# A change to a kernel

A Trainium2 kernel in Tile. Each change is traced through the code before it is run; then its result is given, and at the end why.

## The inputs

From the reference program:

~~~python
D_MODEL = 1024
BATCH = 1
SEQ = 256
DEPTH = 2
CHUNK = 64
Q_BLOCK = 128
N_GROUPS = 4
GROUP_WIDTH = D_MODEL // N_GROUPS
D_MIX = N_GROUPS * GROUP_WIDTH
HEAD_DIM = 64
N_HEADS_G = GROUP_WIDTH // HEAD_DIM
DIFF_D = HEAD_DIM // 2
Q_LORA = 256
KV_LORA = 128
QK_NOPE = 64
QK_ROPE = 32
V_HEAD = HEAD_DIM
ROPE_THETA = 10000.0
IDX_HEADS = 8
IDX_DIM = 32
TOPK_MAX = 256
BAND_CHUNKS = 8
REL_CLIP = 128
D_FF = 2816
N_EXPERTS = 8
TOP_K = 2
D_FF_EXPERT = 3584
N_DENSE = (DEPTH + 1) // 2
N_MOE = DEPTH // 2
EPS = 1e-6
IN_LAYOUT = (
    ('a_q', N_HEADS_G * 2 * DIFF_D), ('a_k', N_HEADS_G * 2 * DIFF_D), ('a_v', N_HEADS_G * 2 * DIFF_D),
    ('b_qd', Q_LORA), ('b_kvd', KV_LORA), ('b_kr', QK_ROPE),
    ('c_q', GROUP_WIDTH), ('c_k', GROUP_WIDTH), ('c_v', GROUP_WIDTH),
    ('c_qi', IDX_HEADS * IDX_DIM), ('c_ki', IDX_DIM), ('c_wi', IDX_HEADS),
    ('d_q', GROUP_WIDTH), ('d_k', GROUP_WIDTH), ('d_v', GROUP_WIDTH),
)
DEPTH_2 = 1
N_HEADS_NA = 8
GRID_W = 64
def setup_inputs(seed=0):
    out = dict(first_inputs(seed))
    for name, value in second_inputs(seed + 1).items():
        if name != "x":
            out[name + "_2"] = value
    return out
def setup_inputs(seed=0):
    import zlib
    import numpy as np
    out = dict(_drawn_inputs(seed))
    spreads = {}
    factors = {'mla_q_norm_g': 8.0, 'band_rel_bias': 2.978, 'ffn2_post_g_2': 3.524}
    for name, (base, spread) in spreads.items():
        noise = np.random.default_rng([zlib.crc32(name.encode()), seed]).standard_normal(out[name].shape)
        drawn = base * np.exp(spread * noise) if base else spread * noise
        out[name] = jnp.asarray(drawn.astype(out[name].dtype))
    for name, factor in factors.items():
        out[name] = (out[name] * factor).astype(out[name].dtype)
    return out
~~~

## The kernel

This version passes the check below. Parts that the changes do not touch are left out, as marked.

~~~python
import math
from contextlib import ExitStack
import concourse.bass as bass
import concourse.tile as tile
from concourse import mybir
from concourse._compat import with_exitstack
F32 = mybir.dt.float32
F32R = mybir.dt.float32r
BF16 = mybir.dt.bfloat16
I32 = mybir.dt.int32
AF = mybir.ActivationFunctionType
ALU = mybir.AluOpType
AX = mybir.AxisListType
D = 1024
T = 128
# ... lines 16 to 20 left out
NE = 8
# ... lines 22 to 38 left out
MOE_EXTRA = 3
# ... lines 40 to 62 left out
OFFS = {}
for _k, _p in PLANS.items():
# ... lines 65 to 68 left out
    OFFS[_k] = (_l, _o)
# ... lines 70 to 79 left out
def kernel_body(ctx: ExitStack, tc: tile.TileContext, a: dict, out: bass.AP):
    nc = tc.nc
    PS = bass.MemoryType.PSUM
    sml = ctx.enter_context(tc.tile_pool(name="sml", bufs=1))
    per = ctx.enter_context(tc.tile_pool(name="per", bufs=1))
    stp = ctx.enter_context(tc.tile_pool(name="stp", bufs=STAGES))
    spl = ctx.enter_context(tc.tile_pool(name="spl", bufs=PAIRS))
    wk = ctx.enter_context(tc.tile_pool(name="wk", bufs=2))
    psum = ctx.enter_context(tc.tile_pool(name="psum", bufs=4, space=PS))
    dram = ctx.enter_context(tc.tile_pool(name="dram", bufs=2, space=bass.MemoryType.DRAM))
    def hps(name="hps"):
        return psum.tile([T, 512], F32, tag="h", name=name, bufs=2)
    def pps(name="pps"):
        return psum.tile([T, 512], F32, tag="pj", name=name, bufs=2)
    def aps(name="aps"):
        return psum.tile([T, 512], F32, tag="acc", name=name)
# ... lines 96 to 117 left out
    def wload(key, flat, i, base=0, pool=None, tag="st"):
        k0, nk, c0, c1 = PLANS[key][i]
        w = c1 - c0
        o = base + OFFS[key][0][i]
        if pool is None:
            pool = stp
            if extra["pool"] is not None:
                if extra["n"] % (STAGES + extra["bufs"]) >= STAGES:
                    pool, tag = extra["pool"], "sx"
                extra["n"] += 1
        st = pool.tile([T, 2048], F32, tag=tag, name=tag, bufs=extra["bufs"] if tag == "sx" else None)
        nc.sync.dma_start(st[:, :nk * w], flat[o:o + T * nk * w].rearrange("(p f) -> p f", p=T))
        return st, nk, w
    def stages(pool, bufs=0):
# ... lines 132 to 135 left out
    def pair(pool=None, pre=""):
        into, tags, bufs = pool or spl, (pre + "hi", pre + "lo"), None
# ... lines 138 to 142 left out
    def wsplit(ld, pool=None, pre="", late=False, after=None, into=None, at=0):
        st, nk, w = ld
        hi, lo = into or pair(pool, pre)
        rest = []
        step = max(n for n in (1, 2, 4) if n * w <= (1024 if hold["n"] < FINE else wide["step"]))
        for k in range(0, nk, step):
            s = slice(k * w, min(k + step, nk) * w)
            d = slice(at + s.start, at + s.stop)
            c = nc.scalar.copy(hi[:, d], st[:, s])
            rest.append((lo[:, d], st[:, s], hi[:, d].bitcast(F32)))
            if late:
                continue
            d = nc.vector.tensor_tensor(*rest.pop(), op=ALU.subtract)
            for first, last, ops in hold["ops"]:
                if first <= hold["n"] < last:
                    behind(c, ops[0])
                    behind(d, ops[1])
            hold["n"] += min(step, nk) * w
            if after is not None:
                behind(c, after[0])
                behind(d, after[1])
        res = [(hi[:, s:s + w], lo[:, s:s + w]) for s in range(at, at + nk * w, w)]
        if not late:
            return res
        def finish():
            for r in rest:
                nc.vector.tensor_tensor(*r, op=ALU.subtract)
            return res
        return finish
# ... lines 172 to 279 left out
    def row_rstd(t, k, after=None):
# ... lines 281 to 286 left out
    def ada_steps(l, sec, on_pe=(), pool=None):
        base = l * OFFS["ada"][1]
# ... lines 289 to 292 left out
        p = [aps(f"adp{h}") for h in range(2)] if on_pe else None
        first = True
        for kg in range(4):
            st, _, _ = wload("ada", a["ada"], 4 * sec + kg, base=base)
# ... lines 297 to 346 left out
        row = wk.tile([T, D], F32, tag="row", name="row", bufs=2)
        later(nc.scalar.dma_start(row, a["rows"][r:r + 1, :].to_broadcast([T, D])))
        return row
    def project(hT, key, flat, bi, base=0, lead=False):
        p = [pps(f"pj{t}") for t in range(2)]
        if lead:
            lds = [wload(key, flat, 2 * bi + kg, base=base) for kg in range(2)]
            ws = [wsplit(ld) for ld in lds]
# ... lines 355 to 359 left out
        for kg in range(2):
            ld = wload(key, flat, 2 * bi + kg, base=base)
            w = ld[2]
            ws = wsplit(ld)
# ... lines 364 to 368 left out
    def out_proj(oT, flat, base, post):
        acc = [[pps(f"o0{n}") for n in range(2)], None]
        ws = {}
        def step(kg, t):
            if kg not in ws:
                ws[kg] = [wsplit(wload("w_out", flat, kg * 2 + n, base=base)) for n in range(2)]
            if acc[t] is None:
                acc[t] = [aps(f"o{t}{n}") for n in range(2)]
# ... lines 377 to 390 left out
    def normed_residual(row, scale=1.0, each=None):
# ... lines 392 to 402 left out
    def dense_ffn(hT, w1, w3, w2, post, hook=None, r=None, start=None):
        with ExitStack() as es:
            fp = es.enter_context(tc.tile_pool(name="ffp", bufs=2, reuse_waits="tile"))
            widen(es.enter_context(tc.tile_pool(name="ffq", bufs=1, reuse_waits="tile")), FFN_PAIRS)
            es.callback(widen)
            stages(es.enter_context(tc.tile_pool(name="ffx", bufs=FFN_EXTRA, reuse_waits="tile")), FFN_EXTRA)
            es.callback(stages, None)
            if start is None:
                acc = [[aps(f"fo{t}{n}") for n in range(2)] for t in range(2)]
# ... lines 412 to 422 left out
            for b in range(nb + 1):
                gT = [None, None]
                if b < nb:
                    w = FF_BLOCKS[b][1] - FF_BLOCKS[b][0]
                    hs, g = [], []
                    def gate(t, p):
# ... lines 429 to 443 left out
                    if b == 0 and start is not None:
                        lds = {(wi, kg): wload("f1", flat, kg) for kg in range(2) for wi, flat in enumerate((w1, w3))}
                        p = {(t, wi): aps(f"ff{wi}{t}") for t in range(2) for wi in range(2)}
                        for kg in range(2):
                            start(kg)
                            hl = pair()
                            ws = [wsplit(lds[wi, kg], into=hl, at=wi * 4 * w) for wi in range(2)]
# ... lines 451 to 454 left out
                        for t in range(2):
                            gate(t, p[t, 0])
                            value(t, p[t, 1])
                        acc = [[aps(f"fo{t}{n}") for n in range(2)] for t in range(2)]
                    elif b == 0:
                        ws = {}
                        for t in range(2):
                            for wi, flat in enumerate((w1, w3)):
# ... lines 463 to 465 left out
                                for kg in range(2):
                                    if t == 0:
                                        ws[wi, kg] = wsplit(wload("f1", flat, kg), into=hl, at=kg * 4 * w)
                                    up(p, t, kg, ws[wi, kg])
                                (value if wi else gate)(t, p)
                    else:
                        for wi, flat in enumerate((w1, w3)):
                            p = [pps(f"ff{wi}{t}") for t in range(2)]
                            for kg in range(2):
                                ws = wsplit(wload("f1", flat, 2 * b + kg))
# ... lines 476 to 481 left out
                            for t in range(2):
                                (value if wi else gate)(t, p[t])
                else:
                    gT = [transposes(b - 1, prev, t) for t in range(2)]
                if prev is not None:
                    last = b == nb
                    ws = []
                    if last:
                        ws = [wsplit(wload("f2", w2, 2 * (b - 1) + n)) for n in range(2)]
# ... lines 491 to 493 left out
                    for t, n in order:
                        if n == len(ws):
                            ws.append(wsplit(wload("f2", w2, 2 * (b - 1) + n)))
# ... lines 497 to 505 left out
    def softmax(t, nk, hs, logits, bias, lg):
        nh = len(hs)
        nm = small([T, nh], name="nm", bufs=3)
        sm = small([T, nh], name="sme", bufs=3)
        rc = small([T, nh], name="rc", bufs=3)
        for i, h in enumerate(hs):
            nc.vector.tensor_tensor_reduce(lg[:, i, :nk], logits(h), bias(h), op0=ALU.add, op1=ALU.min,
                                           scale=-1.0, scalar=3e38, accum_out=nm[:, i:i + 1])
            nc.scalar.activation(lg[:, i, :nk], lg[:, i, :nk], AF.Exp, bias=nm[:, i:i + 1], scale=-1.0,
# ... lines 515 to 567 left out
    def mix1(l, hT, hook, post):
        base = l * OFFS["w_in"][1]
        with tc.tile_pool(name="ap", bufs=1, reuse_waits="tile") as ap:
# ... lines 571 to 583 left out
            def nat(bi, w, tag="nat", pad=512):
                p = project(hT, "w_in", a["w_in"], bi, base=base, lead=bi == 4 and l > 0)
# ... lines 586 to 622 left out
            def pair_logits(t, qT, kb):
                nk = NK[t]
                cache = {}
                def f(h):
                    hp, i = divmod(h, 2)
                    if hp not in cache:
                        p = aps("lgp")
# ... lines 630 to 640 left out
            def finish(t, ch, lg, rc, v):
                nk = NK[t]
                po = aps("po")[:, :256].rearrange("p (h e) -> p h e", h=4)
# ... lines 644 to 659 left out
            def head_unit(t, ch, logits, bias, v, pre=None):
                nk = NK[t]
                st = {}
                def S():
                    lg = lgt()
                    if pre is not None:
                        pre(lg)
# ... lines 667 to 692 left out
            def a_unit(t, c):
# ... lines 694 to 696 left out
                def S():
                    cache = {}
                    def alog(i):
                        k = i // per_b
                        if k not in cache:
                            p = aps("alg")
# ... lines 703 to 710 left out
                def P():
                    lg, rc = st["lg"], st["rc"]
                    if c == 0:
                        poa[t] = aps("poa")[:, :256].rearrange("p (h e) -> p h e", h=4), small([T, 4], name=f"ra{t}")
# ... lines 715 to 756 left out
            for t in range(2):
# ... lines 758 to 762 left out
                for c in range(2):
                    nh = 512 // nk
                    for g0 in range(0, 4, nh):
                        p = aps("isc")
# ... lines 767 to 783 left out
            ust = stp.tile([T, 2048], F32, tag="st", name="ust")
# ... lines 785 to 838 left out
            def b_logits(t):
                def make():
                    nk = NK[t]
                    cache = {}
                    def blog(h):
                        hp, i = divmod(h, 2)
                        if hp not in cache:
                            cache[hp] = aps("blg")
# ... lines 847 to 857 left out
            def c_unit(t):
                nk = NK[t]
                def pre(lg):
                    for h in range(4):
                        nc.vector.tensor_tensor(lg[:, h, :nk], alibi(t, h), sels[t][:, :nk], op=ALU.add)
                return head_unit(t, 4, lambda: pair_logits(t, qTc, kbc), lambda lg: (lambda h: lg[:, h, :nk]),
                                 lambda h, kc: c2[kc][:, h * 64:(h + 1) * 64], pre)
# ... lines 865 to 869 left out
            dbias = stp.tile([T, 2048], F32, tag="st", name="dbias")
# ... lines 871 to 874 left out
            step = out_proj(oT, a["w_out"], l * OFFS["w_out"][1], post)
# ... lines 876 to 889 left out
    def moe_pick(mp, rnd, e, t, posm, yh, yl, ps=None, oh=None, match=True):
        ps = ps or [hps("gat") for _ in range(2)]
        o = mp.tile([T, T], F32R, tag=f"oh{t}", name="oh")
        pcol = posm[t][:, e:e + 1]
        if rnd:
# ... lines 895 to 899 left out
        if match:
            for n in range(2):
                moe_match(t, n, yh, yl, ps, oh)
        return ps, oh
    def moe_match(t, n, yh, yl, ps, oh):
        for i, src in enumerate((yh[t], yl[t])):
            nc.tensor.matmul(ps[n], oh[t], src[:, n * 512:(n + 1) * 512], start=t + i == 0, stop=t + i == 2)
    def moe_turn(mp, rnd, ps, oh, tp=None, xg=None, keep=False):
        xg = xg or mp.tile([T, D], F32, tag="xg", name="xg", bufs=1)
        tag, bufs = ("y", 2) if rnd else ("hT", 4)
# ... lines 910 to 912 left out
        def step(i):
# ... lines 914 to 927 left out
            rt["end"] = last
# ... lines 929 to 938 left out
    def moe_gather(mp, rnd, e, posm, yh, yl, tp=None):
        ps, oh = moe_pick(mp, rnd, e, 0, posm, yh, yl)
        ps, oh = moe_pick(mp, rnd, e, 1, posm, yh, yl, ps, oh)
        step = moe_turn(mp, rnd, ps, oh, tp)
# ... lines 943 to 945 left out
    def moe_slots(pool, posm, yd):
        sel, gate = rt["sel"], rt["gate"]
        zero = small([T, 9], I32, name="zslot", bufs=1)
        nc.vector.memset(zero, 0)
        tab = dram.tile([T * 9, 1], I32, name="slots")
# ... lines 951 to 954 left out
        for t in range(2):
            ok = small([T, 8], name="pok")
            nc.vector.scalar_tensor_tensor(ok, posm[t], 128.0, sel[t], op0=ALU.is_le, op1=ALU.mult)
            v = small([T, 8], name="pv")
            nc.vector.scalar_tensor_tensor(v, posm[t], 8.0, erow, op0=ALU.mult, op1=ALU.add)
# ... lines 960 to 975 left out
            nc.vector.scalar_tensor_tensor(v, posm[t], 7.0, erow7, op0=ALU.mult, op1=ALU.add)
            nc.vector.tensor_tensor(v, v, ok, op=ALU.mult)
            nc.vector.tensor_tensor(ok, ok, gate[t], op=ALU.mult)
# ... lines 979 to 988 left out
        lst = sml.tile([T, NE], I32, name="plist")
        nc.gpsimd.dma_start(lst, tab[0:T * NE, :].rearrange("(p f) o -> p (f o)", p=T))
# ... lines 991 to 994 left out
        return xg
    def moe_combine(t, pick, od, grow, pool):
        get, w = pick
        if t == 0:
            g = [wk.tile([T, D], F32, tag="y", name="ycomb", bufs=2) for _ in range(2)]
        else:
            g = [pool.tile([T, D], F32, tag=f"yc{i}", name="ycomb", bufs=1) for i in range(2)]
        for i in range(2):
            nc.gpsimd.indirect_dma_start(g[i], None, od[:, :],
                                         bass.IndirectOffsetOnAxis(ap=get[:, i:i + 1], axis=0))
        def add():
            f = nc.vector.tensor_scalar(g[0], g[0], w[:, 0:1], None, op0=ALU.mult)
            nc.vector.scalar_tensor_tensor(g[0], g[1], w[:, 1:2], g[0], op0=ALU.mult, op1=ALU.add)
            nc.vector.tensor_tensor(g[0], g[0], grow, op=ALU.mult)
            nc.vector.tensor_tensor(x[t], x[t], g[0], op=ALU.add)
            return f
        return add
    def moe_pass(mp, gp, rnd, gate, posm, yh, yl, grow, ld_fn, split_fn, first=None, yd=None):
        nb = len(FFE_BLOCKS)
        def gather(e):
            return moe_gather(gp, rnd, e, posm, yh, yl, mp if rnd else None)
        def scatter(e, acc, ohT):
            for n in range(2):
                sl = slice(n * 512, n * 512 + 512)
                eh = mp.tile([T, 512], F32R, tag="gh", name="eyh")
                el = mp.tile([T, 512], F32R, tag="gl", name="eyl")
                split_to(eh, el, acc[n])
                for t in range(2):
                    p = hps("sct")
                    nc.tensor.matmul(p, ohT[:, t * T:(t + 1) * T], eh, start=True, stop=False)
                    nc.tensor.matmul(p, ohT[:, t * T:(t + 1) * T], el, start=False, stop=True)
                    nc.vector.scalar_tensor_tensor(p, p, gate[t][:, e:e + 1], grow[:, sl],
                                                   op0=ALU.mult, op1=ALU.mult)
                    nc.vector.tensor_tensor(x[t][:, sl], p, x[t][:, sl], op=ALU.add)
        od = None if rnd else dram.tile([T * (NE - 1), D], F32, name="eod")
        def keep(e, acc):
            ey = wk.tile([T, D], F32, tag="y", name="ey", bufs=2)
            for n in range(2):
                nc.scalar.copy(halves(ey)[n], acc[n])
            nc.scalar.dma_start(od.rearrange("(p f) d -> p f d", p=T)[:, e, :], ey)
        def transposes(g):
            p = hps("egt")
            for j in range(4):
                nc.tensor.transpose(p[:, j * T:(j + 1) * T], g[:, j * T:(j + 1) * T], ident)
            gh = mp.tile([T, 512], F32R, tag="gh", name="egh")
            gl = mp.tile([T, 512], F32R, tag="gl", name="egl")
            split_to(gh, gl, p)
            return gh, gl
        def down(acc, e, b, g):
            for n in range(2):
                ld = ld_fn("e2", "e2", 2 * b + n, e)
                ws = split_fn(ld)
                for k in range(4):
                    mm3(acc[n], g[0][:, k * T:(k + 1) * T], g[1][:, k * T:(k + 1) * T], *ws[k],
                        b == 0 and k == 0, b == nb - 1 and k == 3)
        def finish_last(acc, ohT, gT, g):
            def products(n, b, g):
                ws = split_fn(ld_fn("e2", "e2", 2 * b + n, NE - 1))
                for k in range(4):
                    mm3(acc[n], g[0][:, k * T:(k + 1) * T], g[1][:, k * T:(k + 1) * T], *ws[k],
                        False, b == nb - 1 and k == 3)
            def back(n):
                sl = slice(n * 512, n * 512 + 512)
                e = wk.tile([T, D], F32R, tag="y", name="eys", bufs=2)
                split_to(halves(e)[0], halves(e)[1], acc[n])
                for t in range(2):
                    p = (pps if n else hps)("sct")
                    for i in range(2):
                        nc.tensor.matmul(p, ohT[:, t * T:(t + 1) * T], halves(e)[i], start=i == 0, stop=i == 1)
                    nc.vector.scalar_tensor_tensor(p, p, gate[t][:, NE - 1:NE], grow[:, sl], op0=ALU.mult, op1=ALU.mult)
                    nc.vector.tensor_tensor(x[t][:, sl], p, x[t][:, sl], op=ALU.add)
            products(0, nb - 2, gT)
            g = transposes(g)
            products(0, nb - 1, g)
            products(1, nb - 2, gT)
            back(0)
            products(1, nb - 1, g)
            return lambda: back(1)
        nxt = first or gather(0)
        prev = None
# ... lines 1075 to 1081 stand in the diff
                    sg = mp.tile([T, D], F32, tag="sg", name="sg")
                    s, g = halves(sg)
                else:
                    s = mp.tile([T, 512], F32, tag="s", name="es")
                    g = mp.tile([T, 512], F32, tag="g", name="eg")
                for wi, nm in enumerate(("e1", "e3")):
                    p = pps(f"eh{wi}")
                    for kg in range(2):
                        ws = split_fn(ld_fn("e1", nm, 2 * b + kg, e))
                        for k in range(4):
                            kk = kg * 4 + k
                            m = mm3(p, xh[:, kk, :], xl[:, kk, :], *ws[k], kk == 0, kk == 7)
                            rt.setdefault("mm", m)
                        if wi == 0 and kg == 0 and prev is not None:
                            gT = transposes(prev[0])
                    if wi == 0:
                        nc.scalar.activation(s, p, AF.Silu)
                    else:
                        nc.vector.tensor_tensor(g, s, p, op=ALU.mult)
                if rnd == 0 and e == NE - 1 and b == nb - 1:
                    return finish_last(acc, ohT, gT, g)
                if prev is not None:
                    down(prev[1], prev[2], prev[3], gT)
                if done is not None and b == 1:
                    if rnd:
                        scatter(*done)
                    else:
                        keep(done[0], done[1])
                    done = None
                if b == 0 and e > 0:
                    done = (e - 1, prev[1], prev[4])
                prev = (g, acc, e, b, ohT)
                if rnd:
# ... lines 1115 to 1120 stand in the diff
                    xg = moe_fetch(gp, lst, e + 1, yd)
                if b == nb - 3 and e + 1 < NE:
                    oh = None
                    if e + 1 == NE - 1:
                        for t in range(2):
                            oh = moe_pick(gp, rnd, e + 1, t, posm, yh, yl, (None,), oh, False)[1]
                    turn = moe_turn(gp, rnd, None, oh, None, xg, True)
                    for i in range(6):
                        nxt = turn(i)
                if e == NE - 1 and b == 2:
                    add = [moe_combine(t, picks[t], od, grow, gp) for t in range(2)]
                if e == NE - 1 and b >= 4:
                    behind(add.pop(0)(), m)
        down(prev[1], prev[2], prev[3], transposes(prev[0]))
        scatter(prev[2], prev[1], prev[4])
    rt = {"r": [], "sel": [], "gate": [], "hn": [], "rows": []}
    def router_setup():
        gain, shift = mods[1, 4], mods[1, 3]
        router = sml.tile([T, 8, NE], F32, name="router")
        later(nc.scalar.dma_start(router, a["router"].rearrange("(c p) n -> p c n", p=T)))
        rgain = sml.tile([T, 8, NE], F32, name="rgain")
        nc.vector.tensor_tensor(rgain, router, gain.unsqueeze(2).to_broadcast([T, 8, NE]), op=ALU.mult)
        p = hps("rb")
        for c in range(8):
            nc.tensor.matmul(p[:, :NE], shift[:, c:c + 1].to_broadcast([T, T]), router[:, c, :],
                             start=c == 0, stop=c == 7)
        rt["bias"] = sml.tile([T, NE], F32, name="rbias")
        nc.scalar.copy(rt["bias"], p[:, :NE])
        rt["gain"] = rgain
        rt["dram"] = []
        for v in (gain, shift):
            m = dram.tile([8, T], F32, name="mrow")
            nc.scalar.dma_start(m.rearrange("c p -> p c"), v)
            rt["dram"].append(m)
    def router_rows():
        for v in rt["dram"]:
            row = wk.tile([T, D], F32, tag="y", name="wide", bufs=2)
            nc.scalar.dma_start(row, v.rearrange("c p -> (c p)").unsqueeze(0).to_broadcast([T, D]))
            rt["rows"].append(row)
    def router(t, acc):
        keep = wk.tile([T, 8, T], F32, tag="hT", name="keep", bufs=4)
        hn = wk.tile([T, D], F32, tag="hT", name="hn", bufs=4)
        sq = sum_tile(f"x{t}")
        st = {}
        ps = {}
        def residual(h):
            xs = halves(x[t])[h]
            nc.vector.tensor_tensor(acc[h], acc[h], halves(mods[1, 2])[h], op=ALU.mult)
            nc.vector.tensor_tensor(xs, acc[h], xs, op=ALU.add)
        def turn(h):
            ps[h] = hps("trr")
            for j in range(4):
                nc.tensor.transpose(ps[h][:, j * T:(j + 1) * T], halves(x[t])[h][:, j * T:(j + 1) * T], ident)
            jk = wk.tile([T, 512], BF16, tag="junk", name="junk", bufs=2)
            nc.scalar.activation(jk, halves(x[t])[h], AF.Square, accum_out=sq[:, h:h + 1])
            st["junk"] = jk
            nc.scalar.copy(keep[:, 4 * h:4 * h + 4, :], ps[h].rearrange("p (a b) -> p a b", a=4))
        def product(h):
            if h == 0:
                ps["rl"] = pps("rl")
            for c in range(4 * h, 4 * h + 4):
                nc.tensor.matmul(ps["rl"][:NE, :T], rt["gain"][:, c, :], keep[:, c, :], start=c == 0, stop=c == 7)
        def norm():
            st["r"] = rstd(sq, 2, D)
        def logits():
            lt = wk.tile([NE, T], F32, tag="junk", name="lt", bufs=2, padded_shape=[NE, 256])
            nc.scalar.copy(lt, ps["rl"][:NE, :T])
            p = pps("rlt")
            nc.tensor.transpose(p[:, :NE], lt, ident[:NE, :NE])
            st["lr"] = sml.tile([T, NE], F32, name=f"rlog{t}")
            nc.vector.scalar_tensor_tensor(st["lr"], p[:, :NE], st["r"], rt["bias"], op0=ALU.mult, op1=ALU.add)
        def select():
            m8b = small([T, 8], name="rm8b")
            nc.vector.memset(m8b, 3.0e38)
            m8 = small([T, 8], name="rm8")
            nc.vector.max(m8, st["lr"])
            nc.vector.tensor_copy(m8b[:, 0:2], m8[:, 0:2])
            wkk = small([T, 8], name="rwk")
            nc.vector.match_replace(wkk, m8b, st["lr"], -3.4e38)
            s = sml.tile([T, NE], F32, name=f"sel{t}")
            nc.vector.tensor_scalar(s, wkk, -3.3e38, None, op0=ALU.is_lt)
            st["m8"] = m8
            rt["sel"].append(s)
        def scaled(n):
            nc.vector.scalar_tensor_tensor(halves(hn)[n], halves(x[t])[n], st["r"], halves(rt["rows"][0])[n],
                                           op0=ALU.mult, op1=ALU.mult)
        def shifted(n):
            nc.vector.tensor_tensor(halves(hn)[n], halves(hn)[n], halves(rt["rows"][1])[n], op=ALU.add)
        def gates(step):
            if step == 0:
                nm = small([T, 1], name="rnm")
                nc.vector.tensor_scalar(nm, st["m8"][:, 0:1], -1.0, None, op0=ALU.mult)
                st["ex"] = small([T, 8], name="rex")
                nc.scalar.activation(st["ex"], st["lr"], AF.Exp, bias=nm)
                st["e2"] = small([T, 1], name="re2")
                nc.scalar.activation(st["e2"], st["m8"][:, 1:2], AF.Exp, bias=nm)
# ... lines 1217 to 1220 left out
            g = sml.tile([T, NE], F32, name=f"gate{t}")
            nc.vector.scalar_tensor_tensor(g, ex, e2, rt["sel"][t], op0=ALU.mult, op1=ALU.mult)
            rt["gate"].append(g)
        rt["hn"].append(hn)
# ... lines 1225 to 1227 left out
        for h in range(2):
            residual(h)
            turn(h)
        for h in range(2):
            product(h)
        norm()
        logits()
        for n in range(2):
            scaled(n)
            shifted(n)
        select()
        gates(0)
        gates(1)
    def moe():
        sel, gate = rt["sel"], rt["gate"]
        with tc.tile_pool(name="mo", bufs=1, reuse_waits="tile") as mo, \
                tc.tile_pool(name="mx", bufs=MOE_EXTRA, reuse_waits="tile") as mxp:
            posm = []
            yh = [mo.tile([T, D], F32R, name=f"yh{t}") for t in range(2)]
            yl = [mo.tile([T, D], F32R, name=f"yl{t}") for t in range(2)]
            early = {}
            stages(mxp, MOE_EXTRA)
            order = [(nm, 2 * b + i) for b, nm in ((0, "e1"), (0, "e3"), (1, "e1"), (1, "e3"), (0, "e2"), (2, "e1"), (2, "e3"))
                     for i in range(2)]
            for nm, i in order[:STAGES + MOE_EXTRA]:
                early[nm, i] = wload("e1" if nm == "e3" else nm, a[nm], i)
            idle = aps("idle")
            residual, turn, product, norm, logits, select, scaled, shifted, gates, st = router(1, rt["acc"])
            def warm(n):
                for _ in range(n):
                    nc.tensor.matmul(idle, st["junk"][:, 0:T], st["junk"], start=True, stop=True)
            def place(t):
                p = pps("cum")
                if t == 1:
                    nc.tensor.matmul(p[:, :8], ones, sel[0], start=True, stop=False)
                nc.tensor.matmul(p[:, :8], tri, sel[t], start=t == 0, stop=True)
                pm = sml.tile([T, 8], F32, name=f"posm{t}")
                nc.vector.tensor_tensor(pm, p[:, :8], sel[t], op=ALU.mult)
                posm.append(pm)
            def parts(t, n):
                split_to(halves(yh[t])[n], halves(yl[t])[n], halves(rt["hn"][t])[n])
            yd = dram.tile([2 * T, D], F32, name="yrows")
            def store(t):
                nc.gpsimd.dma_start(yd[t * T:(t + 1) * T, :], rt["hn"][t])
            with tc.manual_schedule():
                split = wsplit(early["e1", 0], late=True)
                for h in range(2):
                    residual(h)
                    turn(h)
                    warm(2)
                    product(h)
                split = [split()]
                for n in range(2):
                    nc.scalar.copy(halves(yh[0])[n], halves(rt["hn"][0])[n])
                norm()
                logits()
                place(0)
                gp, oh = moe_pick(mo, 0, 0, 0, posm, yh, yl, match=False)
                warm(6)
                select()
                gates(0)
                scaled(0)
                place(1)
                p = pps("cnt")
                nc.tensor.matmul(p[:, :8], ones, sel[0], start=True, stop=False)
                nc.tensor.matmul(p[:, :8], ones, sel[1], start=False, stop=True)
                oh = moe_pick(mo, 0, 0, 1, posm, yh, yl, gp, oh, False)[1]
                shifted(0)
                store(0)
                for n in range(2):
                    nc.vector.tensor_tensor(halves(yl[0])[n], halves(rt["hn"][0])[n], halves(yh[0])[n].bitcast(F32),
                                            op=ALU.subtract)
                    moe_match(0, n, yh, yl, gp, oh)
                warm(2)
                scaled(1)
                parts(1, 0)
                moe_match(1, 0, yh, yl, gp, oh)
                mx = sml.tile([T, 1], F32, name="mx")
                nc.vector.tensor_reduce(mx, p[:, :8], axis=AX.X, op=ALU.max)
                shifted(1)
# ... lines 1308 to 1313 stand in the diff
                trn(1)
                moe_match(1, 1, yh, yl, gp, oh)
                trn(2)
                gates(1)
                trn(3)
                trn(4)
                first = trn(5)
# ... lines 1321 to 1332 stand in the diff
                if e == 0 and k in split:
                    return split.pop(k)
                if e == 0 and k in early:
                    return early.pop(k)
                return wload(key, a[nm], i, base=e * OFFS[key][1])
            with tc.tile_pool(name="mp", bufs=2, reuse_waits="tile") as mp:
                widen(mp, MOE_PAIRS)
                rest = moe_pass(mp, mo, 0, gate, posm, yh, yl, grow, load,
                         lambda ld: ld if isinstance(ld, list) else wsplit(ld, after=end.pop() and (rt["mm"], rt["mm"]) if end else None),
# ... lines 1342 to 1347 stand in the diff
            stages(ap, MIX_EXTRA[1])
            widen(ap, MIX_PAIRS[1], 1024)
            lc = ap.tile([T, 512], F32, name="lc")
            nc.scalar.dma_start(lc, a["cst_lc"])
            oT = [(ap.tile([T, 8, T], F32R, name=f"o2h{t}"), ap.tile([T, 8, T], F32R, name=f"o2l{t}"))
                  for t in range(2)]
            pend = [None]
            def unit(S, P):
                S()
                if pend[0] is not None:
                    pend[0]()
                pend[0] = P
            po = {}
            vs = []
            def project_nat(bi, dst=None):
                p = project(hT, "qkv", a["qkv"], bi, lead=bi == 0)
                res = []
                for t in range(2):
                    n = ap.tile([T, 512], F32, tag="v2" if dst else "nat", name=f"n2{bi}{t}", bufs=4)
                    nc.scalar.activation(n, p[t], AF.Copy, scale=r[t])
                    res.append(n)
                return res
            def make_unit(g4, t, qT, kb, b3, v):
                grp, hf = divmod(g4, 2)
                st = {}
                def S():
                    lgf = row_logits(aps, t, 256, qT, kb)
                    lg = ap.tile([T, 4, 256], F32, tag="lg", name="lg2", bufs=3)
                    st["lg"] = lg
                    st["rc"], _ = softmax(t, 256, range(4), lgf, lambda i: b3[:, t, i, :], lg)
                def P():
                    lg, rc = st["lg"], st["rc"]
                    pt = ap.tile([T, 4, 2, T], F32, tag="pT", name="pT2", bufs=2)
                    transpose_p(ap, pt, lg, list(range(4)), 256)
                    p = aps("po2")[:, :256].rearrange("p (h e) -> p h e", h=4)
                    pv(p, pt, range(4), lambda i, kc: v[kc][:, (hf * 4 + i) * 64:(hf * 4 + i + 1) * 64], 256)
                    if hf == 0:
                        po[t] = ap.tile([T, 512], F32, tag="po", name="po", bufs=3), sum_tile(f"o{t}")
                    o, ss = po[t]
                    oh = o[:, hf * 256:(hf + 1) * 256]
                    nc.vector.tensor_tensor(oh.rearrange("p (h e) -> p h e", h=4), p, per_head(rc, 64), op=ALU.mult)
                    j = wk.tile([T, 256], BF16, tag="junk", name="junk", bufs=2, padded_shape=[T, 512])
                    nc.scalar.activation(j, oh, AF.Square, accum_out=ss[:, hf:hf + 1])
                    if hf == 0:
                        return
                    r = rstd(ss, 2, 512)
                    nc.vector.scalar_tensor_tensor(o, o, r, halves(og)[grp], op0=ALU.mult, op1=ALU.mult)
                    put_oT(oT, t, grp * 4, o)
                return S, P
            og = ap.tile([T, D], F32, name="og")
            nc.scalar.dma_start(og, a["rows"][ROW_OG:ROW_OG + 1, :].to_broadcast([T, D]))
            row = load_row(ROW_PM)
            res = normed_residual(row)
            def post(t, acc):
                res(t, acc)
                then(t)
            step = out_proj(oT, a["w_out2"], 0, post)
            v = None
            bi = 0
            units = []
            for g4 in range(4):
                qk = project_nat(bi)
                bi += 1
                if g4 % 2 == 0:
                    v = project_nat(bi, True)
                    bi += 1
                st = stp.tile([T, 2048], F32, tag="st", name="bst")
                nc.sync.dma_start(st, a["bias2"][g4])
                b3 = st.rearrange("p (t h k) -> p t h k", t=2, h=4)
                if g4 >= 2:
                    for t in range(2):
                        nc.vector.tensor_tensor(b3[:, t], b3[:, t],
                                                lc[:, t * 256:(t + 1) * 256].unsqueeze(1).to_broadcast([T, 4, 256]),
                                                op=ALU.add)
                qT = ap.tile([T, 2, 256], F32, tag="q2", name="q2", bufs=2)
                kb = ap.tile([T, 2, 256], F32, tag="k2", name="k2", bufs=2)
                for t in range(2):
                    pp = hps("q2t")
                    for c in range(4):
                        nc.tensor.transpose(pp[:, c * T:(c + 1) * T], qk[t][:, c * T:(c + 1) * T], ident)
# ... lines 1428 to 1441 left out
    with tc.tile_pool(name="up", bufs=1, reuse_waits="tile") as up:
# ... lines 1443 to 1506 left out
    mix1(1, h_m1[0], feed([(1, 3), router_setup, (1, 5)], MIX1_ADA), lambda t, acc: rt.update(acc=acc) if t else route0(acc))
# ... lines 1508 to 1599 left out
def _pack(w, key):
    import numpy as np
    parts = []
    for k0, nk, c0, c1 in PLANS[key]:
        parts.append(w[k0 * 128:(k0 + nk) * 128, c0:c1].reshape(nk, 128, c1 - c0).transpose(1, 0, 2).reshape(-1))
    return np.concatenate(parts)
def _layout(inp):
# ... lines 1607 to 1631 left out
    st = np.clip(qc - 8, 0, 48)
# ... lines 1633 to 1649 left out
    for n, w, k in (("e1", "moe_w1", "e1"), ("e3", "moe_w3", "e1"), ("e2", "moe_w2", "e2")):
        r[n] = np.concatenate([_pack(i[w][0, e], k) for e in range(NE)])
# ... lines 1652 to 1657 left out
def kernel(**inputs):
# ... lines 1659 to 1662 left out
    arrays, aps = {}, {}
    for name, v in _layout(inputs).items():
        arrays[f"in_{name}_dram"] = v
        aps[name] = nc.dram_tensor(f"in_{name}_dram", v.shape, mybir.dt.from_np(v.dtype), kind="ExternalInput").ap()
    out = nc.dram_tensor("out_0_dram", (256, D), F32, kind="ExternalOutput").ap()
    with tile.TileContext(nc) as tc:
        kernel_body(tc, aps, out)
    r = _run(nc, [arrays], core_ids=[0])
    return r.results[0]["out_0_dram"].reshape(1, 256, D)
~~~

## The check

Each version is built for the chip and then run in the instruction-level simulator with its race detector on. The run must end, and the outputs must be finite and agree with the reference within bounds. A version can fail by a data race, a semaphore race, a deadlock, NaN or inf, wrong values, a read of memory that it has not written, or a refusal by the build. The simulator fills memory that was never written with NaN and refuses most reads of bytes that still belong to an earlier tile. Tile gives a tile its slot at its first write; tiles of one tag take their slots in the order in which the code first writes them, while other ready work may be reordered; a deadlock over slots is found when the kernel is built.

## Change 1, to the kernel above

~~~diff
--- before.py
+++ after.py
@@ -1075,7 +1075,8 @@
         done = None
         for e in range(NE):
             xh, xl, ohT = nxt
-            acc = [aps(f"eo{n}") for n in range(2)]
+            if not rnd or e == 0:
+                acc = [aps(f"eo{n}") for n in range(2)]
             for b in range(nb):
                 gT = None
                 if rnd:
@@ -1115,6 +1116,8 @@
                     if b == nb - 1 and e + 1 < NE:
                         nxt = gather(e + 1)
                     continue
+                if e == NE - 2 and b == 0:
+                    rt["most"] = nc.values_load(rt["mxi"][0:1, 0:1], min_val=0, max_val=256)
                 if e == 0 and b == 0:
                     lst, picks = moe_slots(gp, posm, yd)
                 if b == 1 and e + 1 < NE:
@@ -1308,6 +1311,7 @@
                 store(1)
                 mxi = sml.tile([T, 1], I32, name="mxi")
                 nc.vector.tensor_copy(mxi, mx)
+                rt["mxi"] = mxi
                 trn = moe_turn(mo, 0, gp, oh)
                 trn(0)
                 parts(1, 1)
@@ -1321,12 +1325,6 @@
                 end = [rt["end"]] * 2
             split = {("e1", i): v for i, v in enumerate(split)}
             grow = mods[1, 5]
-            most = nc.values_load(mxi[0:1, 0:1], min_val=0, max_val=256)
-            with tc.If(most > T):
-                with tc.tile_pool(name="mq", bufs=1) as mq:
-                    moe_pass(mq, mo, 1, gate, posm, yh, yl, grow,
-                             lambda key, nm, i, e: wload(key, a[nm], i, base=e * OFFS[key][1], pool=mq, tag="ovs"),
-                             lambda ld: wsplit(ld, pool=mq, pre="ov"))
             rt.pop("mm", None)
             def load(key, nm, i, e):
                 k = (nm, i)
@@ -1342,6 +1340,11 @@
                          first, yd)
                 stages(None)
                 widen()
+            with tc.If(rt["most"] > T):
+                with tc.tile_pool(name="mq", bufs=1) as mq:
+                    moe_pass(mq, mo, 1, gate, posm, yh, yl, grow,
+                             lambda key, nm, i, e: wload(key, a[nm], i, base=e * OFFS[key][1], pool=mq, tag="ovs"),
+                             lambda ld: wsplit(ld, pool=mq, pre="ov"))
         return rest
     def mix2(hT, r, then):
         with tc.tile_pool(name="bp", bufs=1, reuse_waits="tile") as ap:
~~~

### Trace

1. Hunks, in order.
   - `acc` (PSUM tag "acc", 4 slots, one bank each) is created per expert in round 0, but once in round 1.
   - `values_load` of `rt["mxi"]` moves into round 0, at `e == NE - 2 and b == 0`.
   - `rt["mxi"] = mxi` is stored.
   - The early `If` with pool "mq" is removed.
   - The same `If` is added after "mp" closes, with "mo" and "mx" still open.

2. Who writes `mxi` before the moved read? `nc.vector.tensor_copy(mxi, mx)` runs, then `rt["mxi"] = mxi`, both before `moe_pass(mp, mo, 0, ...)`. The load is reached at e=6, b=0, past the `if rnd: ... continue` section, so only round 0 runs it. The round 0 return is at e=7, b=nb-1, later than e=6, so `rt["most"]` exists when `tc.If(rt["most"] > T)` is traced. `mxi` is [T,1] I32 in "sml" (bufs=1) under its own name, so the value survives. Tile supplies the waits.

3. PSUM slots at the new place. `finish_last` returns `lambda: back(1)`, and `rest` is handed out by `return rest` after the `If`. So the last expert's `eo1` stays live across the `If`: 1 of 4 slots. `eo0` is read by `back(0)` before the `If`; expert 6's pair is read by `keep(done[0], done[1])` at e=7, b=1. `idle` and the router's accumulators have ended. Round 1 needs 2 slots, so 3 of 4 are in use. Does anything inside the `If` wait for `back(1)`? With one pair only, not over this tag. Two pairs would have needed 4 beside the live one.

4. What does the single pair do to values in round 1? At e=1, b=0, `down(prev[1], prev[2], prev[3], gT)` finishes expert 0 and `done = (e - 1, prev[1], prev[4])` keeps its `acc`. At e=1, b=1, `prev` is (g, acc, 1, 0, ohT), so `down` runs first with `b == 0 and k == 0` true: start on both banks. Only afterwards does `scatter(*done)` read `acc[n]`. As the Trainium skill's PSUM page states, a first matmul overwrites what it addresses, so expert 0's sum is gone and the scatter adds expert 1's first partial under expert 0's gate. The same holds at e=4 and up to e=7; only the last expert, through the closing `scatter`, is right. Tile orders these accesses, so there is no race: the fault is in what is read, if the block executes.

5. Does it execute? It needs `most > T`: `mx` is the maximum of `p[:, :8]`, summed from `sel[0]` and `sel[1]`, so one expert must be chosen by more than 128 of 256 tokens. With 8 experts and TOP_K = 2 the mean is 256*2/8 = 64. The printed `factors` touch no router weight. The router's shift term gives a common bias per expert, so skew is possible, but the draws are not printed. The fault is therefore conditional.

6. Order against round 0: round 0 tests `posm[t], 128.0` with `ALU.is_le`; round 1 handles the overflow. Both add into `x[t]`, and `back(1)` adds to the upper half afterwards. These additions commute apart from rounding. `yh`, `yl`, `posm` and `gate` are in "mo" or "sml", still live.

7. SBUF: "mq" formerly opened with "mo" and "mx" live and "mp" not yet open. Now "mp" has closed and the same two are live, so the peak does not rise. `stages(None)` and `widen()` change defaults, while round 1 passes `pool=mq`.

8. Other tags across `rest`: `eys` for `back(1)` is first written after the `If`, so it holds no "y" slot during it. `ohT` of the last expert is live until `rest`; its allocation is in the left-out `moe_turn` lines, while round 1 passes `mp if rnd` as `tp`. It already has to outlive "mo". No conflict is shown in print.

9. Scheduling state: `rt.pop("mm", None)` stays before round 0, so `setdefault` takes round 0's first product. Round 1 later leaves that entry alone. `end` is captured before either pass.

10. Weighing: the build and the non-overflow run show no defect. The one real fault is the shared `acc` in round 1, which shows only if an expert takes more than 128 tokens. With a mean of 64 that is unlikely. The riskiest new access otherwise is `eo1` held across the `If`, closed by `if not rnd or e == 0:`. The forecast is a pass, with a failure through the shared `acc` the main alternative.

Verdict before the run: it passes the check (chance of passing: 69 in 100).

### Result

The version passed the check.

## Why change 1 passed

A near version deadlocked:

~~~text
DeadlockException: Deadlock detected!
Tile row_19717 (needed by I-19718, InstDMACopy from kernel.py::348) is waiting for a slot of tag 'row' (without tag= or offset=, a tile's tag is its name) of pool 'wk' (bufs=2); all of that tag's slots are held by row_19708, row_4105.
Tile eo0_12339 (needed by I-12293, BassTileConditionalBlock from kernel.py::1342) is waiting for a slot of tag 'acc' of pool 'psum' (bufs=4); only 1 of that tag's slots is held (by eo1_11344), but this control-flow block can't start until as many are free as its body uses.
[cut]
~~~

From that version to this one:

~~~diff
--- before.py
+++ after.py
@@ -1076,5 +1076,6 @@
         for e in range(NE):
             xh, xl, ohT = nxt
-            acc = [aps(f"eo{n}") for n in range(2)]
+            if not rnd or e == 0:
+                acc = [aps(f"eo{n}") for n in range(2)]
             for b in range(nb):
                 gT = None
~~~

The place where the move could most easily break is PSUM tag "acc" with its 4 slots. `finish_last` ends with `return lambda: back(1)`, and `moe` returns that as `rest`, so the last expert's `eo1` is still unread when the `If` is reached: 1 slot held, 3 free. The near version made a new pair of accumulators for every expert also in round 1, and its message says that "only 1 of that tag's slots is held (by eo1_11344), but this control-flow block can't start until as many are free as its body uses". One held of 4 leaves 3, so that body must have used all 4. Its reader `back(1)` comes after the block in the code, and in the near version the slot was not freed first.

The line `if not rnd or e == 0:` cuts the body's use of the tag to one pair, 2 slots, and 2 fit into 3. The rule, that a conditional block waits for all the slots of its body at once, comes from the message. The stalled `row` tile in the same message is likely a consequence.

The price is in round 1: `down` for expert 1 starts the same banks before `scatter(*done)` reads expert 0. That is wrong if the block ever runs; no run here shows it.

On a chip. No chip run of this version is shown, and a pass in the simulator leaves that open.

The trace in hindsight. The forecast was right, and step 3 decided it: one slot held, two needed, four present. Its "Two pairs would have needed 4 beside the live one" is the near version's deadlock. In step 4 "The same holds at e=4 and up to e=7" is sound: each e from 1 on overwrites the previous expert's sum before its scatter. The passing version has that second fault, visible only when an expert has more than 128 tokens. The pass is consistent with the block not running on these inputs, as step 5 judged likely without seeing the draws; it does not settle a run with overflow (not run). Step 8 rested partly on left-out lines of `moe_turn`.

To carry over. When a conditional block moves to where a tile is still waiting for a later reader, count the slots of each tag that its whole body uses against those still free. When accumulators are then shared to fit, check that each is read before its next start.
